# A change to a kernel

A Trainium2 kernel in raw Bass. Each change is traced through the code before it is run; then its result is given, and at the end why.

## The inputs

From the reference program:

~~~python
D_MODEL = 1024
BATCH = 1
SEQ = 512
DEPTH = 2
GRID_W = 64
CTX_LEN = 256
HEAD_DIM = 64
A_HEADS = D_MODEL // 128
A_KV_HEADS = A_HEADS // 4
A_GROUP = A_HEADS // A_KV_HEADS
B_HEADS = D_MODEL // 256
B_VDIM = 2 * HEAD_DIM
A_WIDTH = A_HEADS * HEAD_DIM
B_WIDTH = B_HEADS * B_VDIM
D_MIX = A_WIDTH + B_WIDTH
A_Q = A_HEADS * HEAD_DIM
A_KV = A_KV_HEADS * HEAD_DIM
B_QK = B_HEADS * 2 * HEAD_DIM
B_V = B_HEADS * B_VDIM
COL_SIZES = (A_Q, A_KV, A_KV, B_QK, B_QK, B_V)
D_IN = sum(COL_SIZES)
D_FF = ((8 * D_MODEL // 3 + 127) // 128) * 128
CONV_W = 3
Q_BLOCK = 128
ROPE_THETA = 10000.0
EPS = 1e-6
kernel_name = "hybrid_gqa_diffattn_convffn_dit"
_drawn_inputs = setup_inputs
def setup_inputs(seed: int = 0) -> dict:
    key = jax.random.key(seed)
    ks = jax.random.split(key, 24)
    f32 = jnp.float32
    nrm = lambda k, shape, s: jax.random.normal(k, shape, f32) * s
    return {
        "x": nrm(ks[0], (BATCH, SEQ, D_MODEL), 1.0),
        "c": nrm(ks[1], (BATCH, D_MODEL), 1.0),
        "ctx": nrm(ks[2], (BATCH, CTX_LEN, D_MODEL), 1.0),
        "c_ctx": nrm(ks[3], (D_MODEL,), 1.0),
        "w_ada": nrm(ks[4], (DEPTH, D_MODEL, 6 * D_MODEL), 0.3 * D_MODEL ** -0.5),
        "b_ada": nrm(ks[5], (DEPTH, 6 * D_MODEL), 0.02),
        "g_attn": 1.0 + nrm(ks[6], (DEPTH, D_MODEL), 0.02),
        "w_in": nrm(ks[7], (DEPTH, D_MODEL, D_IN), D_MODEL ** -0.5),
        "g_qa": 1.0 + nrm(ks[8], (DEPTH, HEAD_DIM), 0.02),
        "g_ka": 1.0 + nrm(ks[9], (DEPTH, HEAD_DIM), 0.02),
        "lam_q1": nrm(ks[10], (DEPTH, HEAD_DIM), 0.1),
        "lam_k1": nrm(ks[11], (DEPTH, HEAD_DIM), 0.1),
        "lam_q2": nrm(ks[12], (DEPTH, HEAD_DIM), 0.1),
        "lam_k2": nrm(ks[13], (DEPTH, HEAD_DIM), 0.1),
        "g_sub": 1.0 + nrm(ks[14], (DEPTH, B_VDIM), 0.02),
        "w_o": nrm(ks[15], (DEPTH, D_MIX, D_MODEL), D_MIX ** -0.5),
        "g_ffn": 1.0 + nrm(ks[16], (DEPTH, D_MODEL), 0.02),
        "w_up": nrm(ks[17], (DEPTH, D_MODEL, 2 * D_FF), D_MODEL ** -0.5),
        "conv_w": nrm(ks[18], (DEPTH, CONV_W, 2 * D_FF), CONV_W ** -0.5),
        "conv_b": nrm(ks[19], (DEPTH, 2 * D_FF), 0.02),
        "w_down": nrm(ks[20], (DEPTH, D_FF, D_MODEL), D_FF ** -0.5),
        "g_final": 1.0 + nrm(ks[21], (D_MODEL,), 0.02),
    }
def setup_inputs(seed=0):
    import zlib
    import numpy as np
    out = dict(_drawn_inputs(seed))
    spreads = {}
    factors = {'g_attn': 8.0,
     'g_qa': 8.0,
     'g_ka': 8.0,
     'lam_q1': 8.0,
     'lam_k1': 8.0,
     'lam_q2': 4.483,
     'lam_k2': 3.747,
     'g_sub': 8.0,
     'g_ffn': 8.0,
     'conv_b': 8.0,
     'g_final': 2.742}
    for name, (base, spread) in spreads.items():
        noise = np.random.default_rng([zlib.crc32(name.encode()), seed]).standard_normal(out[name].shape)
        drawn = base * np.exp(spread * noise) if base else spread * noise
        out[name] = __import__('jax').numpy.asarray(drawn.astype(out[name].dtype))
    for name, factor in factors.items():
        out[name] = (out[name] * factor).astype(out[name].dtype)
    return out
~~~

## The kernel

This version passes the check below. Parts that the changes do not touch are left out, as marked.

~~~python
import math
from contextlib import ExitStack
import concourse.bass as bass
from concourse import mybir
D = 1024
DEPTH = 2
SEQ, CTX = 512, 256
TOK = SEQ + CTX
GRID_W = 64
P = 128
HD = 64
KT = D // P
A_HEADS, A_KV, B_HEADS = D // 128, D // 512, D // 256
FF_TILES = ((8 * D // 3 + 127) // 128)
EPS = 1e-6
# ... lines 16 to 21 left out
B_TILE = 6
HEADS = B_TILE - 1
QUAD, BLOCK = 32, 256
N_BLOCKS = TOK // BLOCK
HEAD_ROWS = QUAD * N_BLOCKS
LAYER_UNITS = IN_TILES + KT + 2 * FF_TILES + len(PARTS) * KT
N_UNITS = DEPTH * LAYER_UNITS
RAW, RING = 2, 4
# ... lines 30 to 33 left out
FIRST_GROUP = 4
# ... lines 35 to 42 left out
ADA_PER_PAIR = [1, 2, 2]
ADA_IN_DOWN = [KT, KT, KT // 2]
ADA_MIXED = MID_END + PARTS[0] + KT
# ... lines 46 to 52 stand in the diff
S_IDENT, S_ONES = 0, 128
S_BADA = 256
S_GATTN = S_BADA + DEPTH * N_ADA
S_GFFN = S_GATTN + DEPTH * KT
S_GFIN = S_GFFN + DEPTH * KT
S_CONV = S_GFIN + KT
S_GSUB = S_CONV + DEPTH * 2 * FF_TILES * 4
S_GQ = S_GSUB + DEPTH
S_GK = S_GQ + DEPTH
# ... lines 62 to 68 stand in the diff
    return [(0, SEQ), (SEQ, TOK)] if l < DEPTH - 1 else [(0, SEQ)]
def unit0(l):
    return l * LAYER_UNITS
def in_unit(l, u):
    return unit0(l) + u
def wo_unit(l):
    return unit0(l) + IN_TILES
def half_unit(l, d, second):
# ... lines 77 to 82 stand in the diff
    return up_unit(l, part) + 2 * PARTS[part]
def bank_of(c):
    return 2 * ((c % LAYER_UNITS - IN_TILES) % 4)
# ... lines 86 to 105 left out
def mixing_plan(l, counts):
    ops = []
    def op(eng, kind, us, pos, need, **kw):
        x = dict(kw, eng=eng, kind=kind, us=us, pos=pos, need=[n for n in need if n is not None], l=l)
        ops.append(x)
        return x
    groups = token_groups(l)
    a_order = [(g, j, half) for j in range(A_HEADS // 2) for g in range(len(groups)) for half in range(2 - g)]
    items = []
    for g, j, half in a_order:
        t0 = groups[g][0] + half * 256
        items.append(dict(kind="A", g=g, j=j, t0=t0, t1=t0 + 256, lanes=4))
    n_a = len(items)
    for b in range(B_HEADS):
        for g, (t0, t1) in enumerate(groups):
            items.append(dict(kind="B", g=g, j=b, t0=t0, t1=t1, lanes=(t1 - t0) // P))
    for n, it in enumerate(items):
# ... lines 123 to 126 left out
    at_b = [next(it["n"] for it in items if it["kind"] == "B" and it["j"] == b) for b in range(B_HEADS)]
# ... lines 128 to 142 left out
    plan = dict(l=l, items=items, units=units)
    for y in units:
# ... lines 145 to 147 left out
        else:
            w = windows[(u - B_TILE) // 3]
            at = spread(*w, 4)[(u - B_TILE) % 3:][:1] * 3
            step = (w[1] - w[0]) / 3
# ... lines 152 to 155 left out
    def project(y):
        u = y["u"]
        y["slices"] = []
        for g, (t0, t1) in enumerate(y["groups"]):
# ... lines 160 to 163 left out
            else:
# ... lines 165 to 167 left out
                for k, at in zip(ks, pos):
                    need = list(before.values()) + [y.get("WL")]
# ... lines 170 to 191 left out
        before = rope_free.get(u < 12)
# ... lines 193 to 321 left out
    def attention(it):
        nonlocal n_pair, slot, prev_pair, n_t, prev_item
        n = it["n"]
        B = it["kind"] == "B"
# ... lines 326 to 338 left out
        for qi, qt in enumerate(it["qt"]):
            at = n - 1 + (qi + .2) / nq
            need = [k["LO"], q["LO"]]
# ... lines 342 to 348 left out
            for m in range(2):
# ... lines 350 to 352 left out
                need = [mx]
# ... lines 354 to 390 left out
        nt = len(it["kt"])
        cols = it["lanes"] * P
        it["cols"] = cols
        for j, kt in enumerate(it["kt"]):
            tid = n_t
            n_t += 1
            need = list(it["PS"]) if j == 0 else [it["T"][-1]]
# ... lines 398 to 408 left out
            need = [lo, it["V"][-1] if it["V"] else None, v["VL"][-1]]
# ... lines 410 to 416 left out
        need = [it["V"][-1]]
# ... lines 418 to 444 left out
    for it in items:
# ... lines 446 to 448 left out
    at = at_b[3] - .9
    o_split = {}
    for k in (2, 3, 0, 1):
        need = [it["done"] for it in a_items] + [a_items[-1]["S"][-1]]
        if k < 2:
            need.append(units[-1]["AD"])
# ... lines 455 to 460 stand in the diff
        n = len(jobs)
        start = [jobs[-1]["EA"]] if jobs else list(bank[7].values())
        for i, (dt, need, what) in enumerate(chunks):
            last = op("PE", kind, dt, 1000 + n + .01 * i, start + need + ([last] if last else []), job=n, what=what,
# ... lines 465 to 470 left out
    unit_job = {}
    for d in part_tiles(l):
# ... lines 473 to 477 left out
        unit_job[u] = x["part"]
        if d % 2:
            c = wo_unit(l) + RING + u
            wh = op("ACT", "WH", 1.06, 700 + d, [x["last"]], c=c, P=x["last"])
            wl = op("POOL", "WL", 2.45, 700 + d, [wh], c=c, WH=wh)
# ... lines 483 to 489 stand in the diff
    now = dict.fromkeys(engines, 0.)
    order = {e: [] for e in engines}
# ... lines 492 to 527 left out
def backbone(nc, x_in, cc_in, small_in, lam_in, tab_in, first_in, ada_in, w_in, out, x_spill, c_spill):
# ... lines 529 to 535 left out
    KB = 1024
    R_X = base
    R_H = R_X + 32 * KB
    R_QKV = R_H + 48 * KB
    R_O = R_QKV + 54 * KB
# ... lines 541 to 543 left out
    at = [R_SMALL]
    def place(name, shape, dt, offset):
        return nc.alloc_sbuf_tensor_at(name, shape, dt, offset=offset)
    def small(name, shape, dt=f32):
        n = 4
        for s in shape[1:]:
            n *= s
        a = place(name, shape, dt, at[0])
        at[0] += -(-n // 32) * 32
        return a
# ... lines 554 to 561 left out
    qa_lo = [place(f"qa_lo{j}", [P, TOK], f32r, R_QKV + (15 + 6 * j) * KB) for j in range(4)]
    a_raw = [place(f"a_raw{u}", [P, TOK], f32, R_QKV + (36 + 3 * u) * KB) for u in range(B_TILE)]
    a_sq = [place(f"a_sq{i}", [P, TOK], f32, R_X + (12 + 3 * i) * KB) for i in range(2)]
    head_r = place("head_r", [HEAD_ROWS, BLOCK], f32, R_X + 18 * KB)
# ... lines 566 to 571 stand in the diff
    qb_hi = [place(f"qb_hi{b}", [P, TOK], f32r, R_QKV + (b_home[b] + 6) * KB) for b in range(B_HEADS)]
    qb_lo = [place(f"qb_lo{b}", [P, TOK], f32r, R_QKV + (b_home[b] + 9) * KB) for b in range(B_HEADS)]
    vb_hi = [place(f"vb_hi{b}", [P, TOK // P, P], f32r, R_QKV + (b_home[b] + 12) * KB) for b in range(B_HEADS)]
    vb_lo = [place(f"vb_lo{b}", [P, TOK // P, P], f32r, R_QKV + (b_home[b] + 15) * KB) for b in range(B_HEADS)]
# ... lines 576 to 578 left out
    straight = [place(f"straight{i}", [P, SEQ], f32, rope_at[i]) for i in range(2)]
    swapped = [place(f"swapped{i}", [P, SEQ], f32, rope_at[i] + 2 * KB) for i in range(2)]
    c_bc = place("c_bc", [P, 2, D], f32, R_X + 24 * KB)
    sqsum = place("sqsum", [P, TOK], f32, R_QKV + 48 * KB)
# ... lines 583 to 589 stand in the diff
    a_lo = place("a_lo", [P, 8, TOK], f32r, R_QKV + 24 * KB)
    o_sb = place("o_sb", [P, KT, TOK], f32, R_O)
    conv_g = place("conv_g", [P, TOK], f32, R_O)
# ... lines 593 to 616 left out
    sm = small("sm", [P, S_END])
# ... lines 618 to 629 left out
    nb = small("nb", [P, 8])
    rs = small("rs", [P, 8])
    ri = small("ri", [P, 8])
    rl = small("rl", [P, 8])
# ... lines 634 to 641 stand in the diff
    def c_held(s):
        return ps[:, 4 + 2 * s:6 + 2 * s, :].rearrange("p a b -> p (a b)")
# ... lines 644 to 653 left out
    ident = sm[:, S_IDENT:S_IDENT + P]
    ones = sm[:, S_ONES:S_ONES + P]
    ctx = ExitStack()
    with ctx:
        ps = ctx.enter_context(nc.psum_tensor("ps", [P, 8, 512], f32))
        def sem(name):
            return ctx.enter_context(nc.semaphore(name))
# ... lines 661 to 693 left out
        head_sd_done = sem("head_sd_done")
        head_r_done = sem("head_r_done")
# ... lines 696 to 701 stand in the diff
        qk_lo_done = sem("qk_lo_done")
        v_turned = sem("v_turned")
# ... lines 704 to 725 left out
        o_copied = sem("o_copied")
        o_added = sem("o_added")
        osq_done = sem("osq_done")
        o_normed = sem("o_normed")
# ... lines 730 to 732 left out
        sqsum_done = sem("sqsum_done")
        ss_done = sem("ss_done")
# ... lines 735 to 740 stand in the diff
        h_hi_done = sem("h_hi_done")
        h_lo_done = sem("h_lo_done")
# ... lines 743 to 774 left out
        def wait_unit(e, c, i=0):
# ... lines 776 to 778 left out
            elif r < IN_TILES + RING:
                e.wait_ge(part_done, parts_before(l) + plans[l]["unit_job"][r - IN_TILES])
            elif r < IN_TILES + KT:
                wait_tile(e, wo_unit(l) + 2 * (r - IN_TILES - RING) + 1)
# ... lines 783 to 795 left out
        def wait_output(e, it):
            if it["kind"] == "A":
                e.wait_ge(o_added, it["OA"]["no"])
            else:
                e.wait_ge(o_copied, it["OC"]["no"])
# ... lines 801 to 804 left out
        def n_tiles(groups):
            return sum((b - a) // P for a, b in groups)
# ... lines 807 to 821 left out
        def part_out(j, c, i):
            _, t0, t1 = parts_of(j)[i]
            at = 512 - (t1 - t0) if i == 0 and len(norms[j]) == 1 else 0
            return ps[:, bank_of(c) + i, at:at + t1 - t0]
        def tile_out(l, c, g):
            t0, t1 = token_groups(l)[g]
            if l == DEPTH - 1 and c - up_unit(l, 0) < RING - 1:
                return ps[:, bank_of(c):bank_of(c) + 2, :].rearrange("p a b -> p (a b)")[:, 512 - SEQ // 2:512 + SEQ // 2]
# ... lines 830 to 840 stand in the diff
        def stat_base(s):
# ... lines 842 to 847 stand in the diff
            def load_unit(c, i=0, first=False):
                if not first:
# ... lines 850 to 874 left out
            sp.dma_start(sm[:, :], small_in).then_inc(small_loaded, 16)
            sp.dma_start(lamv[:, :, :, :].rearrange("p l a k -> p (l a k)"), lam_in).then_inc(small_loaded, 16)
            n_first = FIRST_ADA // FIRST_GROUP
            def load_first(g):
                dst = ada_first[:, g * FIRST_GROUP:(g + 1) * FIRST_GROUP, :].rearrange("p a k -> p (a k)")
                for h in range(2):
                    half = slice(h * FIRST_GROUP * D // 2, (h + 1) * FIRST_GROUP * D // 2)
                    sp.dma_start(dst[:, half], first_in[g, :, half]).then_inc(first_ada_loaded[2 * g + h], 16)
# ... lines 883 to 949 left out
        def _(pool):
# ... lines 951 to 1005 left out
        def _(pe):
            def spread_stats(s, cols, pieces):
                for k, (bank, col) in enumerate(pieces):
                    r = n_r[:, cols + k:cols + k + 1].broadcast_to([P, P])
                    pe.wait_ge(scales_done, stat_index(s) + 1)
                    nc.tensor.matmul(ps[:, bank, col:col + P], r, ident, start=True, stop=True).then_inc(spread_done, 1)
# ... lines 1012 to 1018 left out
                spread_stats(("norm", 0, 0), 0, [(6 + t // 4, (t % 4) * P) for t in range(n_tiles(norms[0]))])
            def part_stats(j, i):
                _, t0, t1 = parts_of(j)[i]
# ... lines 1022 to 1027 left out
            def part_spread(j, i):
                _, t0, t1 = parts_of(j)[i]
# ... lines 1030 to 1085 left out
            def mixing(plan):
# ... lines 1087 to 1113 left out
                def head_squares(x):
# ... lines 1115 to 1119 left out
                    sel = sm[:, S_SEL + n * QUAD:S_SEL + (n + 1) * QUAD]
# ... lines 1121 to 1125 left out
                def head_factors(x):
# ... lines 1127 to 1136 left out
                    for b in range(y["width"] // BLOCK):
                        g, at = divmod(b * BLOCK, SEQ)
                        pair = 2 * (N_BLOCKS * y["place"] + b)
                        rows = hot[:, pair:pair + 2, :].rearrange("p m a -> p (m a)")
# ... lines 1141 to 1173 left out
                def turn(x):
# ... lines 1175 to 1179 left out
                    else:
                        pe.wait_ge(head_normed, last_no(plan["FM"]))
# ... lines 1182 to 1185 left out
                def values(x):
                    it, tid, j, kt = x["it"], x["tid"], x["j"], x["kt"]
                    first, last = j == 0, j == len(it["kt"]) - 1
                    if first:
                        if it["prev"]:
                            wait_output(pe, it["prev"])
                        else:
                            pe.wait_ge(head_normed, last_no(plan["FM"]))
                        pe.wait_ge(v_lo_done, it["v"]["VL"][-1]["no"])
                    pe.wait_ge(pt_lo_done, x["LOT"]["no"])
# ... lines 1196 to 1212 left out
                def output_early(x):
# ... lines 1214 to 1219 left out
                    for k in x["what"]:
                        pe.wait_ge(oa_lo_done, plan["o_split"][k]["no"])
# ... lines 1222 to 1227 left out
                for x in plan["order"]["PE"]:
# ... lines 1229 to 1240 left out
                    elif x["kind"] == "T":
                        turn(x)
# ... lines 1243 to 1267 stand in the diff
                pe.wait_ge(w_lo_done, c + 1)
                for k in ks:
                    if second:
                        pe.wait_ge(o_lo_done, sub_oh[l] + (k + 1) * len(groups))
                    else:
                        pe.wait_ge(oa_lo_done, plans[l]["o_split"][k]["no"])
                    for g, (t0, t1) in enumerate(groups):
                        mm = three(ps[:, bank_of(wo_unit(l) + d) + g, 0:t1 - t0], half_weights(l, d, k, second),
                                   half_output(k, second, t0, t1), k == 0 and (not second or d >= FIRST_OUT[l]),
                                   k == PART_A - 1 and second)
                if ks[-1] == PART_A - 1:
                    mm.then_inc(unit_done if second else part_done, 1)
# ... lines 1280 to 1298 left out
            def first_units(c, n, norm):
                for j in range(n):
                    pe.wait_ge(w_lo_done, c + j + 1)
                    pe.wait_ge(tail_read, TAIL * (norm - 1) + j + 1)
                for i, (g, t0, t1) in enumerate(parts_of(norm)):
# ... lines 1304 to 1306 left out
                    for k in range(KT):
                        pe.wait_ge(h_lo_done, h_no(norm, k, i) + 1)
# ... lines 1309 to 1371 left out
            for l in range(DEPTH):
                groups = token_groups(l)
                if l == 0:
                    first_modulation()
                first_tiles(l)
# ... lines 1377 to 1383 stand in the diff
                    turns, c = n // 2, up_unit(l, part)
                    if part == 0:
# ... lines 1386 to 1403 left out
        def _(act):
            A = nc.scalar.activation
            step = Steps(act, act_step)
            def unit_hi(c, i=0):
                if c >= RING:
                    wait_unit(act, c - RING, i)
                act.wait_ge(w_loaded[c % RAW], 32 * i + 16 * (c // RAW + 1))
                A(w_hi[:, c % RING, :], w_raw[:, c % RAW, :], ACT.Copy).then_inc(w_hi_done, 1)
# ... lines 1412 to 1418 stand in the diff
                A(n_sd[:, dst:dst + cols], ps[:, bank, src:src + cols], ACT.Sqrt, bias=eps[:, :], scale=1.0 / width) \
                    .then_inc(sd_done, 1)
            def part_sd(j, i):
                _, t0, t1 = parts_of(j)[i]
# ... lines 1423 to 1430 left out
            def piece_hi(q):
# ... lines 1432 to 1436 left out
                A(first_hi[q % HI_RING][:, :], w[:, p * PIECE:(p + 1) * PIECE], ACT.Copy).then_inc(first_hi_done, 1)
            def copy_row(g):
                act.wait_ge(first_used, 1 + g * PIECES)
                width = FIRST_GROUP * P
                A(mod_row[:, g * width:(g + 1) * width], ps[0:4, g, 0:width], ACT.Copy).then_inc(mod_row_copied, 1)
# ... lines 1442 to 1454 left out
                stats_sd(("norm", 0, 0), (5, 0, 0), n_tiles(norms[0]), D)
# ... lines 1456 to 1467 left out
            def conditioning(k):
# ... lines 1469 to 1476 left out
                if k == 5:
                    A(c_held(0), c_bc[:, 0, :], ACT.Copy).then_inc(c_held_done, 1)
                if k == KT - 1:
                    A(c_held(1), c_bc[:, 1, :], ACT.Copy).then_inc(c_held_done, 1)
            def tail_hi(c, j):
# ... lines 1482 to 1489 left out
                for n in range(TAIL):
                    act.wait_ge(tail_read, TAIL * (j - 1) + n + 1)
# ... lines 1492 to 1509 left out
            def sqrt_table():
                A(act_scrap[:, :], sm[:, 0:1], ACT.Sqrt)
# ... lines 1512 to 1515 left out
            def square_part(j, i, n):
                _, t0, t1 = parts_of(j)[i]
                d = KT - TAIL + n
                square_x(d, j, t0, t1, squares_base(j) + d + i * TAIL)
            def mixing(plan):
# ... lines 1521 to 1580 left out
                def exponentials(x):
# ... lines 1582 to 1590 left out
                    else:
                        dst = p_sb[:, it["slots"][x["lane"]], 0:k]
                        before = it["freed"][x["lane"]]
                        if before:
                            act.wait_ge(turned, before["T"][-1]["no"])
                        elif it["n"] == 1:
                            act.wait_ge(head_spread, last_no(plan["SP"]))
# ... lines 1598 to 1602 left out
                def turned_hi(x):
                    it, tid = x["it"], x["tid"]
                    n = it["cols"]
                    act.wait_ge(turned, x["T"]["no"])
# ... lines 1607 to 1610 left out
                    A(pt_hi[tid % TURNS][:, 0:n], ps[:, 4 + tid % TURNS, 0:n], ACT.Copy).then_inc(pt_hi_done, 1)
                def output(x):
                    it, n = x["it"], x["it"]["cols"]
                    act.wait_ge(pv_done, x["V"]["no"])
                    if it["kind"] == "A":
                        r = slice(HD * (it["j"] % 2), HD * (it["j"] % 2) + HD)
                        dst = o_sb[r, it["j"] // 2:it["j"] // 2 + 3:2, it["t0"]:it["t1"]]
                        A(dst, ps[0:HD, 6, 0:n].rearrange("p (m t) -> p m t", m=2), ACT.Copy).then_inc(o_copied, 1)
                    else:
# ... lines 1620 to 1623 left out
                        A(o_sb[:, 4 + it["j"], it["t0"]:it["t1"]], ps[:, 6, 0:n], ACT.Copy).then_inc(o_copied, 1)
                def early_hi(x):
                    k = x["k"]
                    act.wait_ge(o_added, plan["last_a"]["OA"]["no"])
                    for m in range(2):
                        act.wait_ge(scores_done[m], plan["last_a"]["S"][-1]["no"])
                    if k < 2:
                        act.wait_ge(roped_done, units[-1]["AD"]["no"])
                    T = groups[-1][1]
                    A(oh[:, k, 0:T], o_sb[:, k, 0:T], ACT.Copy).then_inc(oa_hi_done, 1)
                def part_out_copy(x):
# ... lines 1635 to 1640 left out
                    A(part_o[:, d - FIRST_OUT[l], t0:t1], ps[:, 7, 0:t1 - t0], ACT.Identity, bias=zero[:, :],
                      scale=mod[:, x["g"], gate:gate + 1]).then_inc(part_copied, 1)
                for x in plan["order"]["ACT"]:
                    kind = x["kind"]
                    if kind == "WH":
                        unit_hi(x["c"])
                    elif kind == "OH":
# ... lines 1648 to 1653 stand in the diff
                        A(head_r[:, :], ps[0:HEAD_ROWS, squares_bank, 0:BLOCK], ACT.Sqrt, bias=eps[0:HEAD_ROWS, :], scale=1.0 / HD) \
                            .then_inc(head_sd_done, 1)
                    elif kind == "RH":
                        act.wait_ge(head_r_done, plan["SR"]["no"])
                        A(head_hi[:, :], head_r[:, :], ACT.Copy).then_inc(head_hi_done, 1)
# ... lines 1659 to 1677 left out
            A(silu_wide[:, :, 0:2], silu_cols[:, :, :], ACT.Copy).then_inc(silu_hi_done, 1)
# ... lines 1679 to 1681 left out
            for l in range(DEPTH):
                groups = token_groups(l)
                T = groups[-1][1]
# ... lines 1685 to 1689 left out
                else:
                    act.wait_ge(x_spilled, 16)
                    act.dma_start(x_sb[:, :, 0:SEQ], x_spill).then_inc(x_loaded, 16)
# ... lines 1693 to 1707 stand in the diff
                    act.wait_ge(o_normed, sub_sq[l] + k - 3)
                    output_hi(k)
                if FIRST_OUT[l] > 2:
                    unit_hi(wo_unit(l) + 2 * RING - 1)
                for d in range(KT - TAIL):
                    act.wait_ge(bank_read, evac_index(wo_unit(l) + d) + 1)
                    square_x(d, 2 * l + 1, 0, T, squares_base(2 * l + 1) + d)
                    if d % 2:
                        unit_hi(up_unit(l, 0) + d // 2)
                tail_hi(wo_unit(l) + KT - TAIL, 2 * l + 1)
                for part, n in enumerate(PARTS):
                    pair0 = l * FF_TILES + sum(PARTS[:part])
                    A(act_scrap[:, :], sm[:, 0:1], ACT.Silu)
                    def pairs(i, s=0, part=part, pair0=pair0, groups=groups, T=T, l=l):
                        for half in range(2 * s, 2 * s + 2):
                            for gv, buf in enumerate((conv_g, conv_v)):
# ... lines 1724 to 1726 left out
                                act.wait_ge(a_lo_done, 2 * i + (pair0 + half + 1))
                                for g, (t0, t1) in enumerate(groups):
                                    ins = A(buf[:, t0:t1], tile_out(l, c, g), ACT.Identity,
                                            bias=sm[:, bass.ds(8 * i + (wcol + 3), 1)],
                                            scale=sm[:, bass.ds(8 * i + (wcol + 1), 1)])
                                ins.then_inc(conv_started, 1)
                                unit_hi(c + RING, i)
                            act.wait_ge(bank_read, 4 * i + (evac_index(up_unit(l, part) + 2 * half) + 1))
                            A(conv_g[:, 0:T], conv_g[:, 0:T], ACT.Silu).then_inc(silu_done, 1)
                            act.wait_ge(prod_done, 2 * i + (pair0 + half + 1))
                            A(a_hi[:, 2 * i + half, 0:T], conv_g[:, 0:T], ACT.Copy).then_inc(a_hi_done, 1)
# ... lines 1738 to 1760 left out
        def _(dve):
            V = nc.vector
            step = Steps(dve, dve_step)
# ... lines 1764 to 1802 left out
            def ada_late(part):
                c = MID_ADA + sum(MID_LATE[:part])
                for n in range(c, c + MID_LATE[part]):
                    for s in range(2):
                        ada_stream(n, s)
# ... lines 1808 to 1841 left out
            def stats_scales(s, at, cols):
                dve.wait_ge(sd_done, stat_index(s) + 1)
                V.reciprocal(n_r[:, at:at + cols], n_sd[:, at:at + cols]).then_inc(scales_done, 1)
# ... lines 1845 to 1851 left out
            def add_part(j, i, n):
                _, t0, t1 = parts_of(j)[i]
                d = KT - TAIL + n
                add_squares(d, t0, t1, squares_base(j) + d + i * TAIL)
            def part_scales(j, i):
                _, t0, t1 = parts_of(j)[i]
# ... lines 1858 to 1861 left out
            def part_scaled(j, i, k):
                g, t0, t1 = parts_of(j)[i]
                if j == len(norms) - 1:
                    scale, dst, done = sm[:, S_GFIN + k:S_GFIN + k + 1], y_sb[:, k, t0:t1], y_done
                else:
                    gs = gs1 if j % 2 == 0 else gs2
                    scale, dst, done = gs[:, g, k:k + 1], ht[:, k % 2, t0:t1], ht_done
# ... lines 1869 to 1965 left out
            def mixing(plan):
# ... lines 1967 to 2019 left out
                def reciprocal(x):
                    sid = x["sid"]
                    dve.wait_ge(exp_done, x["EX"]["no"])
                    if x["before"]:
                        dve.wait_ge(scaled_done, x["before"]["no"])
                    V.reciprocal(ri[:, sid % 8:sid % 8 + 1], rs[:, sid % 8:sid % 8 + 1]).then_inc(recip_done, 1)
# ... lines 2026 to 2041 left out
                def output_add(x):
                    it, n = x["it"], x["it"]["cols"]
                    dve.wait_ge(o_copied, it["OC"]["no"])
# ... lines 2045 to 2048 left out
                def early_lo(x):
                    k = x["k"]
                    T = token_groups(l)[-1][1]
# ... lines 2052 to 2055 left out
                for x in plan["order"]["DVE"]:
# ... lines 2057 to 2064 left out
                    elif kind == "SR":
                        dve.wait_ge(head_sd_done, plan["SD"]["no"])
                        V.reciprocal(head_r[:, :], head_r[:, :]).then_inc(head_r_done, 1)
                    elif kind == "RL":
                        dve.wait_ge(head_hi_done, plan["RH"]["no"])
                        V.scalar_tensor_tensor(head_both[:, :], head_hi[:, :].bitcast(f32), sm[0:HEAD_ROWS, S_HALF:S_HALF + 1],
                                               head_r[:, :], ALU.mult, ALU.add).then_inc(head_both_done, 1)
# ... lines 2072 to 2089 left out
                    else:
                        output_add(x)
            step.mark(V.memset(eps[:, :], EPS))
# ... lines 2093 to 2098 stand in the diff
                                                lamv[:, l, 2 * n, :], lamv[:, l, 2 * n + 1, :], 1.0, 0.0,
                                                ALU.mult, ALU.add, lamw[:, 2 * l + n:2 * l + n + 1]))
            V.tensor_scalar(gsub[:, 0:1], sm[:, S_GSUB:S_GSUB + 1], 1.0 - LAM_INIT[0], None, ALU.mult) \
# ... lines 2102 to 2113 left out
            for l in range(DEPTH):
                groups = token_groups(l)
                T = groups[-1][1]
                nt = n_tiles(groups)
                one = sm[0:HEAD_ROWS, S_HOT:S_HALF].rearrange("p (n o) -> p n o", o=1)
# ... lines 2119 to 2150 stand in the diff
                        xs = x_sb[:, x_col, t0:t1]
                        ins = V.scalar_tensor_tensor(xs, ps[:, bank_of(c) + g, 0:t1 - t0],
                                                     mod[:, g, l * N_ADA + gate + x_col:l * N_ADA + gate + x_col + 1],
                                                     xs, ALU.mult, ALU.add)
# ... lines 2155 to 2166 left out
                for d in range(KT - TAIL):
                    if d >= FIRST_OUT[l]:
                        dve.wait_ge(part_added, sum(KT - n for n in FIRST_OUT[:l]) + d - FIRST_OUT[l] + 1)
# ... lines 2170 to 2178 left out
                dve.wait_ge(part_added, sum(KT - n for n in FIRST_OUT[:l + 1]))
                add_squares(KT - TAIL - 1, 0, T, squares_base(2 * l + 1) + KT - TAIL - 1)
                tail(wo_unit(l) + KT - TAIL, 2 * KT, 2 * l + 1)
                for part, n in enumerate(PARTS):
# ... lines 2183 to 2185 left out
                    def pairs(i, s=0, part=part, pair0=pair0, l=l, groups=groups, T=T, ada0=ada0,
                              per_pair=per_pair):
                        for half in range(2 * s, 2 * s + 2):
                            for gv, buf in enumerate((conv_g, conv_v)):
                                c = up_unit(l, part) + 2 * half + gv
                                wcol = S_CONV + (l * 2 * FF_TILES + gv * FF_TILES + sum(PARTS[:part]) + half) * 4
                                dve.wait_ge(conv_started, 4 * i + (2 * (pair0 + half) + gv + 1))
                                for tap in range(2):
# ... lines 2194 to 2203 left out
                                    if tap == 0:
                                        step.wait()
                                ins.then_inc(bank_read, 1)
                            dve.wait_ge(silu_done, 2 * i + (pair0 + half + 1))
# ... lines 2208 to 2210 left out
                            dve.wait_ge(a_hi_done, 2 * i + (pair0 + half + 1))
                            V.tensor_tensor(a_lo[:, 2 * i + half, 0:T], conv_g[:, 0:T],
                                            a_hi[:, 2 * i + half, 0:T].bitcast(f32), ALU.subtract).then_inc(a_lo_done, 1)
# ... lines 2214 to 2253 left out
def kernel(x, c, ctx, c_ctx, w_ada, b_ada, g_attn, w_in, g_qa, g_ka, lam_q1, lam_k1, lam_q2, lam_k2,
# ... lines 2255 to 2277 left out
    sm = np.zeros((P, S_END), f)
# ... lines 2279 to 2287 left out
    sm[:, S_GQ:S_GK] = np.tile(np.asarray(g_qa).T, (2, 1))
    sm[:, S_GK:S_SEL] = np.tile(np.asarray(g_ka).T, (2, 1))
    half = QUAD // 2
    for n in range(HEADS):
        for m in range(2):
            row = 2 * n + m
            for at in (row, half + row):
                sm[m * HD:(m + 1) * HD, S_SEL + n * QUAD + at] = 1
                for b in range(N_BLOCKS):
# ... lines 2297 to 2302 stand in the diff
    ada_order = np.arange(DEPTH * N_ADA)
    ada_order[ADA_MIXED:ADA_MIXED + 2 * PARTS[1]] = \
        (ADA_MIXED + np.arange(2 * PARTS[1])).reshape(2, PARTS[1]).T.reshape(-1)
# ... lines 2306 to 2312 left out
    for l in range(DEPTH):
        cols = [np.arange(ak, ak + P), np.arange(av, av + P)]
# ... lines 2315 to 2342 left out
~~~

## The check

Each version is built for the chip and then run in the instruction-level simulator with its race detector on. The run must end, and the outputs must be finite and agree with the reference within bounds. A version can fail by a data race, a semaphore race, a deadlock, NaN or inf, wrong values, a read of memory that it has not written, or a refusal by the build. The simulator fills memory that was never written with NaN and refuses most reads of bytes that still belong to an earlier tile. The race detector takes semaphore waits and drains, with what follows from them, as order. Queue order serves between TensorE's matmuls and transposes, except in the row-tile case below; on another engine it does not order a compute instruction's write after an earlier compute instruction's read, whatever the distance. It also counts as data races, when nothing orders them, two engines on one PSUM bank and 32-partition quadrant, reads included; two matmuls from different row tiles of one tiling mode into one bank and quadrant; and two Pool instructions in which different Q7 cores both read or both write the same 16 partitions, the cores being counted from each operand's start partition. A wait on an engine's compute instruction covers its earlier compute instructions. Most reads of SBUF or PSUM bytes last written under another tensor's name are refused, padding included.

## Change 1, to the kernel above

~~~diff
--- before.py
+++ after.py
@@ -46,7 +46,7 @@
 TAIL = 4
 STATS_AT, SPREAD_AT = 2, 4
 MID_SLOTS = 4
-MID_LATE = [3, 3, 1, 1, 1, 1]
+MID_LATE = [1, 3, 2, 2, 1, 1]
 FIRST_OUT = [4, 2]
 PART_A = KT // 2
 LAM_INIT = [0.8 - 0.6 * math.exp(-0.3 * l) for l in range(DEPTH)]
@@ -62,7 +62,8 @@
 S_SEL = S_GK + DEPTH
 S_HOT = S_SEL + HEADS * QUAD
 S_HALF = S_HOT + 2 * HEADS * N_BLOCKS
-S_C = S_HALF + 1
+S_ROW = S_HALF + 1
+S_C = S_ROW + QUAD + B_HEADS - 1
 S_END = S_C + 2 * KT
 LAM_COLS = DEPTH * 4 * HD
 def token_groups(l):
@@ -77,6 +78,8 @@
     return wo_unit(l) + (RING + d // 2 if second else (d - FIRST_OUT[l]) // 2 % RING)
 def part_tiles(l):
     return range(FIRST_OUT[l], KT)
+def first_order(l):
+    return [0, 2, 1, 3] if FIRST_OUT[l] > 2 else [0, 1]
 def up_unit(l, part):
     return wo_unit(l) + KT + sum(2 * n + KT for n in PARTS[:part])
 def down_unit(l, part):
@@ -455,6 +458,12 @@
         oh = op("ACT", "OH", .85 if l < DEPTH - 1 else .62, at + .01 * k, need, k=k)
         o_split[k] = op("DVE", "OL", .95 if l < DEPTH - 1 else .69, at + .01 * k, [oh, last_proj], k=k, OH=oh)
     plan["last_a"] = a_items[-1]
+    heads = [[it for it in items if it["kind"] == "B" and it["j"] == b] for b in range(B_HEADS)]
+    plan["heads"] = heads
+    for b in range(B_HEADS - 1):
+        op("ACT", "QS", .85 if l < DEPTH - 1 else .62, at_b[3] + .3 + .05 * b,
+           [it["done"] for it in heads[b] + heads[B_HEADS - 2]], b=b)
+    op("ACT", "TB", 1.5, 499, [t["LOT"]["need"][0] for it in heads[-1] for t in it["T"]])
     jobs, n_part = [], [0]
     def job(kind, chunks, evac, us, **kw):
         last = None
@@ -483,7 +492,7 @@
             if l == 0:
                 op("SP", "LU", .1, 0, [wl], c=c + RAW)
     for d in range(1, FIRST_OUT[l], 2):
-        unit_job[half_unit(l, d, False) - wo_unit(l)] = n_part[0] + d + 1
+        unit_job[half_unit(l, d, False) - wo_unit(l)] = n_part[0] + max(first_order(l).index(x) for x in (d - 1, d)) + 1
     plan["unit_job"], plan["jobs"] = unit_job, len(jobs)
     plan["parts"], plan["o_split"] = n_part[0], o_split
     engines = ["PE", "ACT", "DVE", "POOL", "SP"]
@@ -566,6 +575,10 @@
     head_hi = place("head_hi", [HEAD_ROWS, BLOCK], f32r, R_X + 19 * KB)
     head_both = place("head_both", [HEAD_ROWS, BLOCK], f32r, R_X + 20 * KB)
     hot = place("hot", [HEAD_ROWS, 2 * HEADS * N_BLOCKS, HD], f32r, R_O)
+    sum_eps = place("sum_eps", [P, TOK // P, QUAD], f32, R_QKV + 33 * KB)
+    sub_r = place("sub_r", [HEAD_ROWS, BLOCK], f32, R_QKV + 30 * KB)
+    sub_hi = place("sub_hi", [HEAD_ROWS, BLOCK], f32r, R_QKV + 31 * KB)
+    sub_both = place("sub_both", [HEAD_ROWS, BLOCK], f32r, R_QKV + 32 * KB)
     b_home = [36, 12, 36, 12]
     kb_hi = [place(f"kb_hi{b}", [P, TOK], f32r, R_QKV + (b_home[b] + 0) * KB) for b in range(B_HEADS)]
     kb_lo = [place(f"kb_lo{b}", [P, TOK], f32r, R_QKV + (b_home[b] + 3) * KB) for b in range(B_HEADS)]
@@ -583,7 +596,7 @@
     h_hi = place("h_hi", [P, KT, TOK], f32r, R_H)
     h_lo = place("h_lo", [P, KT, TOK], f32r, R_H + 24 * KB)
     y_sb = place("y_sb", [P, KT, SEQ], f32, R_H)
-    osq = place("osq", [P, 2, TOK], f32, R_QKV + 48 * KB)
+    osq = place("osq", [P, B_HEADS, TOK], f32, R_QKV + 42 * KB)
     oh = place("oh", [P, KT, TOK], f32r, R_QKV)
     ol = place("ol", [P, KT, TOK], f32r, R_QKV + 24 * KB)
     a_hi = place("a_hi", [P, 8, TOK], f32r, R_QKV)
@@ -634,8 +647,7 @@
     n_sd = small("n_sd", [P, 24])
     n_r = small("n_r", [P, 24])
     first_sum = small("first_sum", [P, 24])
-    sum_eps = small("sum_eps", [P, 24])
-    sub_ss = small("sub_ss", [P, 24])
+    hot_cols = small("hot_cols", [HEAD_ROWS, 2 * HEADS * N_BLOCKS], f32r)
     assert at[0] <= nc.sbuf_usable_end, (at[0], nc.sbuf_usable_end)
     def ada_place(c):
         return ada_b[c % 2], c_bc, ada_junk
@@ -696,6 +708,7 @@
         head_hi_done = sem("head_hi_done")
         head_both_done = sem("head_both_done")
         hot_done = sem("hot_done")
+        hot_cols_done = sem("hot_cols_done")
         head_spread = sem("head_spread")
         head_normed = sem("head_normed")
         qk_hi_done = sem("qk_hi_done")
@@ -735,6 +748,11 @@
         sd_done = sem("sd_done")
         sum_eps_done = sem("sum_eps_done")
         sub_ss_done = sem("sub_ss_done")
+        sub_sd_done = sem("sub_sd_done")
+        sub_r_done = sem("sub_r_done")
+        sub_hi_done = sem("sub_hi_done")
+        sub_both_done = sem("sub_both_done")
+        sub_spread = sem("sub_spread")
         scales_done = sem("scales_done")
         spread_done = sem("spread_done")
         ht_done = sem("ht_done")
@@ -830,11 +848,9 @@
             return ps[:, bank_of(c) + g, 0:t1 - t0]
         stat_order = [("norm", 0, 0)]
         for l in range(DEPTH):
-            stat_order += [("sub", l, 0)] + [("norm", 2 * l + n, i) for n in (1, 2) for i in range(2)]
+            stat_order += [("norm", 2 * l + n, i) for n in (1, 2) for i in range(2)]
         def stat_tiles(s):
-            kind, j, i = s
-            if kind == "sub":
-                return 4 * n_tiles(token_groups(j))
+            _, j, i = s
             return n_tiles(norms[0]) if j == 0 else (parts_of(j)[i][2] - parts_of(j)[i][1]) // P
         def stat_index(s):
             return stat_order.index(s)
@@ -842,6 +858,8 @@
             return sum(stat_tiles(r) for r in stat_order[:stat_index(s)])
         sub_oh = [sum((KT - PART_A) * len(token_groups(k)) for k in range(l)) for l in range(DEPTH)]
         sub_sq = [sum(4 for k in range(l)) for l in range(DEPTH)]
+        sub_banks = [[6, 2, 6, 6], [6, 7, 4, 6]]
+        sub_reads = [[None, None, 0, 2], [None, None, None, 0]]
         block = ctx.enter_context(nc.Block())
         @block.sync
         def _(sp):
@@ -1243,25 +1261,58 @@
                     else:
                         values(x)
             def sub_stats(l):
-                nt = n_tiles(token_groups(l))
-                output_part(l, 0, False)
-                for b in range(B_HEADS):
-                    pe.wait_ge(osq_done, sub_sq[l] + b + 1)
+                groups = token_groups(l)
+                nt = n_tiles(groups)
+                blocks = nt * P // BLOCK
+                def eps_rows():
+                    pe.wait_ge(sum_eps_done, l + 1)
                     for t in range(nt):
-                        mm = nc.tensor.matmul(ps[:, 5, b * nt + t:b * nt + t + 1], osq[:, b % 2, t * P:(t + 1) * P],
-                                              ones[:, 0:1], start=True, stop=True)
-                    mm.then_inc(ss_done, 1)
-                output_part(l, 1, False)
+                        b, half = divmod(t, BLOCK // P)
+                        nc.tensor.matmul(ps[b * QUAD:(b + 1) * QUAD, 5, half * P:(half + 1) * P],
+                                         sum_eps[:, t, :], ident, start=half == 0, stop=False)
+                def squares(n):
+                    pe.wait_ge(osq_done, sub_sq[l] + n + 1)
+                    sel = sm[:, S_ROW + B_HEADS - 1 - n:S_ROW + B_HEADS - 1 - n + QUAD]
+                    for b in range(blocks):
+                        mm = nc.tensor.matmul(ps[b * QUAD:(b + 1) * QUAD, 5, 0:BLOCK], sel,
+                                              osq[:, n, b * BLOCK:(b + 1) * BLOCK], start=False, stop=n == B_HEADS - 1)
+                    if n == B_HEADS - 1:
+                        mm.then_inc(sub_ss_done, 1)
+                def factors(n):
+                    pe.wait_ge(hot_cols_done, 1)
+                    pe.wait_ge(sub_both_done, l + 1)
+                    if sub_reads[l][n] is not None:
+                        pe.wait_ge(o_normed, sub_sq[l] + sub_reads[l][n] + 1)
+                    for b in range(blocks):
+                        g, at = divmod(b * BLOCK, SEQ)
+                        c = 2 * (N_BLOCKS * (n // 2) + b) + n % 2
+                        mm = nc.tensor.matmul(ps[:, sub_banks[l][n] + g, at:at + BLOCK],
+                                              hot_cols[0:blocks * QUAD, c:c + 1].broadcast_to([blocks * QUAD, P]),
+                                              sub_both[0:blocks * QUAD, :], start=True, stop=True)
+                    mm.then_inc(sub_spread, 1)
+                eps_rows()
+                for n in range(B_HEADS - 1):
+                    squares(n)
+                output_part(l, 0, False, range(2))
+                squares(B_HEADS - 1)
+                output_part(l, 0, False, range(2, PART_A))
                 pe.wait_ge(part_copied, copies_before(l + 1))
-                for b in range(B_HEADS):
-                    if b >= 1:
-                        pe.wait_ge(o_normed, sub_sq[l] + b)
-                    spread_stats(("sub", l, 0), b * nt, [(6 + t // 4, (t % 4) * P) for t in range(nt)])
-                    if FIRST_OUT[l] > 2:
-                        output_part(l, 2, False, [b])
                 if FIRST_OUT[l] > 2:
+                    factors(0)
+                    factors(1)
+                    output_part(l, 2, False, range(2))
+                    factors(2)
+                    output_part(l, 2, False, range(2, PART_A))
+                    pe.wait_ge(o_normed, sub_sq[l] + 2)
+                    output_part(l, 1, False, range(2))
+                    factors(3)
+                    output_part(l, 1, False, range(2, PART_A))
                     pe.wait_ge(o_normed, sub_sq[l] + B_HEADS)
                     output_part(l, 3, False)
+                else:
+                    output_part(l, 1, False)
+                    for n in range(B_HEADS):
+                        factors(n)
             def output_part(l, d, second, ks=range(PART_A)):
                 groups = token_groups(l)
                 c = half_unit(l, d, second)
@@ -1377,7 +1428,10 @@
                 mixing(plans[l])
                 sub_stats(l)
                 first = wo_unit(l)
-                for d in range(KT - TAIL):
+                for k in range(PART_A):
+                    for d in range(2):
+                        output_part(l, d, True, [k])
+                for d in range(2, KT - TAIL):
                     output_part(l, d, True)
                 tail_units(first + KT - TAIL, PART_A, None, 2 * l + 1)
                 for part, n in enumerate(PARTS):
@@ -1412,7 +1466,7 @@
             def stats_sd(s, at, cols, width):
                 ss_no, k = {}, 0
                 for r in stat_order:
-                    k += B_HEADS if r[0] == "sub" else 1
+                    k += 1
                     ss_no[r] = k
                 bank, src, dst = at
                 act.wait_ge(ss_done, ss_no[s])
@@ -1648,6 +1702,13 @@
                         early_hi(x)
                     elif kind == "EA":
                         part_out_copy(x)
+                    elif kind == "QS":
+                        for it in plan["heads"][x["b"]] + plan["heads"][B_HEADS - 2]:
+                            act.wait_ge(o_copied, it["OC"]["no"])
+                        A(osq[:, x["b"], 0:groups[-1][1]], o_sb[:, 4 + x["b"], 0:groups[-1][1]], ACT.Square) \
+                            .then_inc(osq_done, 1)
+                    elif kind == "TB":
+                        sqrt_table()
                     elif kind == "SD":
                         squares_bank = 3 if l == 0 else 4
                         act.wait_ge(head_ss_done, last_no(plan["ST"]))
@@ -1693,15 +1754,14 @@
                 def output_hi(k):
                     for g, (t0, t1) in enumerate(groups):
                         A(oh[:, k, t0:t1], o_sb[:, k, t0:t1], ACT.Copy).then_inc(o_hi_done, 1)
-                sqrt_table()
                 act.wait_ge(o_copied, last_item["OC"]["no"])
-                for b in range(B_HEADS):
-                    if b >= 2:
-                        act.wait_ge(ss_done, 1 + (B_HEADS + 4) * l + b - 1)
-                    A(osq[:, b % 2, 0:T], o_sb[:, 4 + b, 0:T], ACT.Square).then_inc(osq_done, 1)
+                b = B_HEADS - 1
+                A(osq[:, b, 0:T], o_sb[:, 4 + b, 0:T], ACT.Square).then_inc(osq_done, 1)
+                rows = n_tiles(groups) * P // BLOCK * QUAD
                 act.wait_ge(sub_ss_done, l + 1)
-                cols = B_HEADS * n_tiles(groups)
-                A(n_sd[:, 0:cols], sub_ss[:, 0:cols], ACT.Sqrt, scale=1.0 / P).then_inc(sd_done, 1)
+                A(sub_r[0:rows, :], ps[0:rows, 5, 0:BLOCK], ACT.Sqrt, scale=1.0 / P).then_inc(sub_sd_done, 1)
+                act.wait_ge(sub_r_done, l + 1)
+                A(sub_hi[0:rows, :], sub_r[0:rows, :], ACT.Copy).then_inc(sub_hi_done, 1)
                 for c in range(wo_unit(l) + RING + (KT - FIRST_OUT[l]) // 2, wo_unit(l) + RING + KT // 2 - (FIRST_OUT[l] > 2)):
                     unit_hi(c)
                 for k in range(4, KT):
@@ -2093,6 +2153,7 @@
             V.memset(zero[:, :], 0.0).then_inc(a_lo_done, 1)
             V.memset(silu_wide[:, :, :].bitcast(f32), 0.0).then_inc(silu_cleared, 1)
             dve.wait_ge(small_loaded, 32)
+            V.tensor_copy(hot_cols[:, :], sm[0:HEAD_ROWS, S_HOT:S_HALF]).then_inc(hot_cols_done, 1)
             for l in range(DEPTH):
                 for n in range(2):
                     step(V.tensor_tensor_reduce(ht[:, 0, 0:HD],
@@ -2119,32 +2180,35 @@
                 dve.wait_ge(h_lo_done, h_no(2 * l, KT - 1, 1) + 1)
                 V.tensor_copy(hot[:, :, :], one.broadcast_to([HEAD_ROWS, 2 * HEADS * N_BLOCKS, HD])).then_inc(hot_done, 1)
                 mixing(plans[l])
-                s = ("sub", l, 0)
                 def o_lo(k):
                     for g, (t0, t1) in enumerate(groups):
                         dve.wait_ge(o_hi_done, sub_oh[l] + (k - PART_A) * len(groups) + g + 1)
                         V.tensor_tensor(ol[:, k, t0:t1], o_sb[:, k, t0:t1], oh[:, k, t0:t1].bitcast(f32),
                                         ALU.subtract).then_inc(o_lo_done, 1)
                 cols = B_HEADS * nt
-                V.scalar_tensor_tensor(sum_eps[:, 0:cols], first_sum[:, 0:cols], P * EPS, first_sum[:, 0:cols],
+                sums = first_sum[:, 0:cols].rearrange("p (n t o) -> p t o n", t=nt, o=1)
+                sums = sums.broadcast_to([P, nt, QUAD // B_HEADS, B_HEADS])
+                V.scalar_tensor_tensor(sum_eps[:, 0:nt, :].rearrange("p t (r n) -> p t r n", n=B_HEADS), sums, P * EPS, sums,
                                        ALU.mult, ALU.mult).then_inc(sum_eps_done, 1)
                 if l == 0:
                     ada_late(0)
-                dve.wait_ge(ss_done, 1 + sum(B_HEADS + 4 for _ in range(l)) + B_HEADS)
-                dve.wait_ge(sum_eps_done, l + 1)
-                V.tensor_tensor(sub_ss[:, 0:cols], ps[:, 5, 0:cols], sum_eps[:, 0:cols], ALU.add).then_inc(sub_ss_done, 1)
-                stats_scales(s, 0, cols)
-                if l == 0:
-                    ada_late(1)
+                rows = nt * P // BLOCK * QUAD
+                dve.wait_ge(sub_sd_done, l + 1)
+                V.reciprocal(sub_r[0:rows, :], sub_r[0:rows, :]).then_inc(sub_r_done, 1)
+                dve.wait_ge(sub_hi_done, l + 1)
+                V.scalar_tensor_tensor(sub_both[0:rows, :], sub_hi[0:rows, :].bitcast(f32), sm[0:rows, S_HALF:S_HALF + 1],
+                                       sub_r[0:rows, :], ALU.mult, ALU.add).then_inc(sub_both_done, 1)
                 for b in range(B_HEADS):
-                    dve.wait_ge(spread_done, stat_base(s) + (b + 1) * nt)
+                    dve.wait_ge(sub_spread, sub_sq[l] + b + 1)
                     for g, (t0, t1) in enumerate(groups):
                         ins = V.scalar_tensor_tensor(o_sb[:, 4 + b, t0:t1], o_sb[:, 4 + b, t0:t1], gsub[:, l:l + 1],
-                                                     ps[:, 6 + g, 0:t1 - t0], ALU.mult, ALU.mult)
+                                                     ps[:, sub_banks[l][b] + g, 0:t1 - t0], ALU.mult, ALU.mult)
                     ins.then_inc(o_normed, 1)
                     if b >= 1:
                         o_lo(4 + b - 1)
                 o_lo(KT - 1)
+                if l == 0:
+                    ada_late(1)
                 def update(c, gate, x_col):
                     wait_tile(dve, c)
                     for g, (t0, t1) in enumerate(groups):
@@ -2297,6 +2361,8 @@
                     sm[b * QUAD + at, S_HOT + 2 * (N_BLOCKS * n + b) + m] = 1
     for b in range(N_BLOCKS):
         sm[b * QUAD + half:(b + 1) * QUAD, S_HALF] = -1
+    for at in (B_HEADS - 1, QUAD // 2 + B_HEADS - 1):
+        sm[:, S_ROW + at] = 1
     sm[:, S_C:S_END] = cc.reshape(2, KT, P).transpose(2, 1, 0).reshape(P, -1)
     lam = np.stack([np.asarray(v) for v in (lam_q1, lam_k1, lam_q2, lam_k2)], axis=1).reshape(1, -1)
     lam = np.ascontiguousarray(np.broadcast_to(lam, (P, LAM_COLS)))
~~~

### Trace

1. Hunks in order.
- `MID_LATE` is redistributed.
- `S_ROW` (35 columns) goes into `sm` ahead of `S_C`.
- `first_order` is added and changes `unit_job`.
- `QS` and `TB` join the ACT plan.
- `sum_eps`, `sub_r`, `sub_hi`, `sub_both` are placed at R_QKV+30 to 34 KB. `osq` becomes four tiles at +42 KB. `hot_cols` is new, and the small `sum_eps` and `sub_ss` go.
- Six semaphores are added, "sub" leaves `stat_order`, and `sub_banks` and `sub_reads` appear.
- PE `sub_stats` is rewritten (banks 5, 6, 7, 2, 3, 4), and second halves for d = 0, 1 interleave over k.
- ACT gets `Sqrt` and `Copy` on rows. DVE gets a reciprocal and a hi/lo combine, and `ada_late(1)` moves later.
- The host fills `S_ROW`.

2. `MID_LATE`: 3+3+1+1+1+1 = 10 and 1+3+2+2+1+1 = 10. The total is kept.

3. Does the selector hit the right rows? Ones stand at `S_ROW`+3 and +19, and `sel` for n starts at +3-n. So output rows are n and 16+n: 0/16 for n = 0, 2/18 for n = 2, 3/19 for n = 3. `hot_cols` column `2 * (N_BLOCKS * (n // 2) + b) + n % 2` is hot at b*32 + n and b*32 + 16 + n. They agree. `S_HOT:S_HALF` has 30 columns, equal to the width of `hot_cols`, which is written before `hot_cols_done`.

4. Epsilon rows. `sums` reads `first_sum` at n*nt + t and repeats it 8 times, so slot 4r+n holds head n; rows n and 16+n are r = 0 and 4. The matmul with `ident` turns `sum_eps[:, t, :]` into 32 rows by 128 tokens. Its `start=half == 0` clears the bits of one bank and quadrant. Half 1 has clear bits and overwrites, then `squares` adds over columns 0:256, which is the `has_written` rule in the Trainium skill's "PSUM — Partial Sum Buffer". The scale 1/P gives the old formula.

5. Is bank 5 free for `eps_rows`? `values` waits `pt_lo_done` for every turned tile, and `sum_eps_done` comes after DVE's mixing. Both readers of the turn banks are finished.

6. `osq` at 42 to 54 KB lies on head 2's `qb_hi`, `qb_lo`, `vb_hi`, `vb_lo` (home 36). `QS` waits `o_copied` for `plan["heads"][B_HEADS - 2]`, and each copy waited `pv_done`; that orders PE's reads first. Head 3 lives at 12 to 30 KB. `ol[:, 6]` and `ol[:, 7]` reuse 42 to 48 KB only after `sub_sd_done`, which follows PE's `sub_ss_done`.

7. `sub_r` and `sum_eps` lie within `ol[:, 2]` and `ol[:, 3]`. Where `early_lo` writes is left out; its dependence on `last_proj` hints at the h region, but the printed lines do not settle it.

8. Row chain: `sub_ss_done`, ACT `Sqrt`, `sub_sd_done`, reciprocal, `sub_r_done`, ACT `Copy`, `sub_hi_done`, combine, `sub_both_done`. Every link has a wait. Both SBUF tensor inputs of the combine start at partition 0.

9. Factor banks, layer 0: n = 0 uses 6/7, n = 1 uses 2/3, n = 2 uses 6/7 after `o_normed` 1, n = 3 uses 6/7 after `o_normed` 3. `output_part(l, 2, ...)` takes 4/5 after `sub_both_done`. `output_part(l, 1, ...)` takes 2/3 after `o_normed` 2. No collision appears. Layer 1 uses 6, 7, 4, 6, the last after `o_normed` one past its base.

10. Now the weight ring. `half_unit(0, d, False)` gives `(d - 4) // 2 % 4`: d = 0, 1 use unit wo+2; d = 2, 3 use wo+3. New `unit_job[2]` = n_part + max(index 0, index 2) + 1 = n_part + 3, where the old value was n_part + 2. The count matches PE, which ends first halves in the order 0, 2, 1, 3. Releasing wo+2 therefore needs the end of d = 1.

11. Who waits for that release? ACT, after writing `sub_hi`, runs `unit_hi(c)` for c in `range(wo + 4 + 2, wo + 4 + 4 - 1)`, one trip, c = wo+6. `unit_hi` calls `wait_unit(act, c - RING, i)`, so unit wo+2, r = IN_TILES + 2, whose branch is `e.wait_ge(part_done, parts_before(l) + plans[l]["unit_job"][r - IN_TILES])`. ACT must see the third first half done. Only afterwards comes `for k in range(4, KT)` with `output_hi(k)`.

12. When does PE finish d = 1 in layer 0? The order is `factors(0)`, `factors(1)`, part 2 k 0–1, `factors(2)`, part 2 k 2–3, wait `o_normed` 2, part 1 k 0–1, `factors(3)`, part 1 k 2–3. `part_done` rises only when `ks[-1] == PART_A - 1`, so d = 1 counts after `factors(3)`. That call waits `o_normed` >= 0 + `sub_reads[0][3]` + 1 = 3.

13. Can DVE reach `o_normed` 3? Trip b = 0 gives 1. Trip b = 1 gives 2, then runs `o_lo(4)`, which starts with `dve.wait_ge(o_hi_done, sub_oh[l] + 0 + g + 1)`, a wait for 1 in layer 0. Trip b = 2, the source of 3, stands behind it in the same DVE stream.

14. `o_hi_done` 1 comes only from ACT's `output_hi(4)`, which is behind `unit_hi(wo + 6)`. The circle closes: ACT waits `part_done` n_part + 3; PE waits `o_normed` 3; DVE waits `o_hi_done` 1; ACT has not issued it.

15. Could another increment break it? Before `factors(3)` PE has given the mixing parts plus d = 0 and d = 2, n_part + 2 in all. That satisfied the old `unit_job[2]` but is one short now. Mixing issues hi copies no further than wo+4 and wo+5 (d = 5 and 7), so wo+6 cannot have been done earlier. In the old order d = 0 and d = 1 both ended before the spreads, so ACT passed.

16. Layer 1 for comparison: FIRST_OUT = 2 puts d = 0, 1 in unit 3. Its loop is `range(wo + 7, wo + 8)`, and `output_part(l, 1, False)` precedes all `factors`. That layer would not block.

17. Remaining places. The second halves for d = 0, 1 share unit wo+4, use banks 0/1 and 2/3, and bump `unit_done` in order 0, 1. `ss_no` and `stat_base` drop the sub entries consistently. Small space changes by less than 100 bytes, and the full total cannot be formed.

18. Weighing: the circle of steps 11 to 14 is made of fixed in-order waits in layer 0, present on every schedule and met before any output. The unseen placement in step 7 is only a possibility. The forecast is a deadlock among ACT, PE and DVE in layer 0's sub-normalisation.

Verdict before the run: it deadlocks (chance of passing: 4 in 100).

### Result

The version was refused by the build.

~~~text
AssertionError: scalar_tensor_tensor: in0 lowers to [[24, 128], [1, 6], [0, 8], [6, 4]], which has 3 free dimensions of more than one element; the compiler back end takes at most two besides the partition dimension (contiguous dimensions merge: slice or rearrange the operand so that they do, or issue one scalar_tensor_tensor per outer index) (the compiler back end: "ScalarTensorTensor instruction requires 2D or 3D inputs")
  line 2405, in kernel: backbone(nc, *aps, out, spill, c_spill)
  line 1820, in backbone: @block.vector
  line 2191, in _: V.scalar_tensor_tensor(sum_eps[:, 0:nt, :].rearrange("p t (r n) -> p t r n", n=B_HEADS), sums, P * EPS, sums,
~~~

## Trying a fix

The message says in0 of the `scalar_tensor_tensor` writing `sum_eps` lowers to [[24, 128], [1, 6], [0, 8], [6, 4]]. These are `sums` in layer 0: 6 token tiles, 8 repeats, 4 heads. Steps 1, 0 and 6 do not merge, so three free dimensions remain where two are allowed. The `broadcast_to` line of the change set it off. A repair must keep all 32 slots filled with two free dimensions per instruction. One instruction per tile does that, and `sum_eps_done` rises after the last. No other printed line shows this slip. The build stopped before any run, so the circle of steps 11 to 14 remains: `unit_hi` of wo+6 waits for d = 1 ahead of `output_hi(4)`. It moves behind the `output_hi` loop, where its `part_done` wait can be met.

~~~diff
--- before.py
+++ after.py
@@ -1763,9 +1763,9 @@
                 act.wait_ge(sub_r_done, l + 1)
                 A(sub_hi[0:rows, :], sub_r[0:rows, :], ACT.Copy).then_inc(sub_hi_done, 1)
-                for c in range(wo_unit(l) + RING + (KT - FIRST_OUT[l]) // 2, wo_unit(l) + RING + KT // 2 - (FIRST_OUT[l] > 2)):
-                    unit_hi(c)
                 for k in range(4, KT):
                     act.wait_ge(o_normed, sub_sq[l] + k - 3)
                     output_hi(k)
+                for c in range(wo_unit(l) + RING + (KT - FIRST_OUT[l]) // 2, wo_unit(l) + RING + KT // 2 - (FIRST_OUT[l] > 2)):
+                    unit_hi(c)
                 if FIRST_OUT[l] > 2:
                     unit_hi(wo_unit(l) + 2 * RING - 1)
@@ -2188,7 +2188,9 @@
                 cols = B_HEADS * nt
                 sums = first_sum[:, 0:cols].rearrange("p (n t o) -> p t o n", t=nt, o=1)
-                sums = sums.broadcast_to([P, nt, QUAD // B_HEADS, B_HEADS])
-                V.scalar_tensor_tensor(sum_eps[:, 0:nt, :].rearrange("p t (r n) -> p t r n", n=B_HEADS), sums, P * EPS, sums,
-                                       ALU.mult, ALU.mult).then_inc(sum_eps_done, 1)
+                for t in range(nt):
+                    row = sums[:, t, :, :].broadcast_to([P, QUAD // B_HEADS, B_HEADS])
+                    ins = V.scalar_tensor_tensor(sum_eps[:, t, :].rearrange("p (r n) -> p r n", n=B_HEADS), row, P * EPS, row,
+                                                 ALU.mult, ALU.mult)
+                ins.then_inc(sum_eps_done, 1)
                 if l == 0:
                     ada_late(0)
~~~

Each instruction now reads [0, 8], [6, 4] in layer 0 ([0, 8], [4, 4] in layer 1) and writes 32 contiguous values, so the shape rule is met. With `unit_hi` later, `output_hi(4)` follows `o_normed` 1, DVE reaches `o_normed` 3 and PE ends d = 1, which releases wo+6. The move keeps the order of weight units. The risks are left-out: where `early_lo` writes, how SP orders the `ada_late` loads, and the f32r stationary operand with step 0. Passing is more likely than not. Chance of passing: 62 in 100.

The patched version failed with a semaphore race.

~~~text
SemaphoreRace: DVE (I-14188) increments semaphore 133:w_lo_done from 24 to 25 and is not ordered after SP (I-302)'s wait for it >= 24, which can be met by Pool (I-853) (incremented it to 24) and also by this update: on hardware the wait may pass after either.
~~~

### A second try, on top of the first

The build refusal and the circle are gone: the run now has DVE raising `w_lo_done` to 25, and a race that they hid shows. With 2304 input columns in 18 tiles, wo is 18, so 25 reports unit wo+6. Pool's 24 reports wo+5, the last `WL` of layer 0's mixing. SP waits for 24, likely before reusing a raw slot. DVE's low part needs `unit_hi` of wo+6, but nothing orders it after Pool's 24. The old order likely came through `ada_late`: six units stood ahead of it, and `MID_LATE` now leaves 1 + 3, which fit in `MID_SLOTS`. DVE has to wait for the count itself. The place after `o_lo(KT - 1)` precedes that update, since ACT converts wo+6 after `o_normed` 4.

~~~diff
--- before.py
+++ after.py
@@ -2210,4 +2210,5 @@
                         o_lo(4 + b - 1)
                 o_lo(KT - 1)
+                dve.wait_ge(w_lo_done, wo_unit(l) + RING + (KT - FIRST_OUT[l]) // 2)
                 if l == 0:
                     ada_late(1)
~~~

The wait counts 18 + 4 + 2 = 24 in layer 0 and wo + 7 in layer 1, both given by `WL` steps inside the mixing, so it can always be met. DVE's 25 then follows the increment that SP's wait counted, which makes it safe. No value or placement changes. The remaining risk is another order that the six earlier `ada_late` units supplied, on raw slots or modulation slots, or a data fault later in the run. Chance of passing: 66 in 100.

The patched version passed the check.

The run confirms a version that passes, though it was not run on a chip. The added wait cures the race reported in the first run by supplying a missing order. It gives up DVE starting `ada_late(1)` before Pool's 24. Just before DVE's low part would serve too, but that line is left out. That DVE's 25 is wo+6 and that `ada_late` gave the old order are guesses at left-out lines. The move of `unit_hi` was not tested alone.

## Why change 1 failed

The builder allows `scalar_tensor_tensor` at most two free dimensions of more than one element per operand, after contiguous ones merge. This rule comes from the message. Before the change the operands were flat slices of `first_sum` and `sum_eps`, with one free dimension each.

The first run showed a second fault. An increment that a wait did not count but that could meet it too has to be ordered after that wait or after the increments it counted. Here it was ordered after neither: had DVE's increment landed before Pool's, SP's wait could have passed while Pool's work on its unit was unfinished. The added DVE wait supplies the second of the two orders.

On a chip. The build refuses this version, so no program exists and nothing reaches a chip.

The trace in hindsight. Step 4 is where the refusal was missed. What it says of the values of `sums`, "repeats it 8 times", is right, but it took the operand to be legal without writing down its steps and counts.

The circle of steps 11 to 14 holds when recounted, but no run met it: the build stopped first, and the first patch already moved `unit_hi` behind the `output_hi` calls. Step 18 and the verdict still forecast the wrong outcome, a deadlock, because a build refusal precedes any wait.

Step 2 compared only the totals of `MID_LATE`. It did not ask which orders hung on the number of units that DVE takes before a given point. The race on `w_lo_done` went unforecast. That the new split exposed it is likely, but it rests on left-out lines. The change also moved `ada_late(1)` behind `o_lo(KT - 1)`, which step 1 lists and no later step traces. The runs do not separate the effect of the split from that of the move.

To carry over. When a change feeds a `scalar_tensor_tensor` a rearranged and broadcast view, write out each operand's step and count pairs, merge the contiguous ones, and check that at most two free dimensions of more than one element remain. When a semaphore is raised by two engines and a wait counts the first's increment but not the second's, check that the second engine's increment is ordered after the first's, or after each wait that the first's is meant to meet.
